# Transformer layer with paged attention, dilated window attention and gated FFN

A Trainium2 kernel in raw Bass, and a series of changes to it. Each change is traced through the code, then its result is given.

The kernel runs one transformer layer on a prompt of 256 tokens and 64 sample tokens, with the main fp32 matmul operands split into a high and a low F32R part. For the projections SP streams weight panels into `raw`, ACT writes `w_hi`, Vector writes `w_lo`, and PE runs one unit per 128 output columns, ordered by `raw_ld`, `hi_done`, `lo_done`, `unit_done` and `acc_free`. For the sample attention each of 8 batches has KPG = 23 pages of keys and values. Pool loads them into the three-slot rings `kraw` and `vraw`, ACT and Vector split them, and PE works on the keys of one batch while it applies the values of the batch before. SBUF tensors are placed by offset and may share bytes, and explicit semaphore counts order accesses across engines.

## The inputs

The reference program's inputs, by name, type and shape:

~~~text
x_prompt: float32 [1, 256, 2048]
x_sample: float32 [8, 8, 2048]
cache_fox_k: float32 [1, 160, 128, 8, 128]
cache_fox_v: float32 [1, 160, 128, 8, 128]
cache_fox_logf: float32 [1, 160, 128, 8]
page_table: int32 [8, 16]
cache_win1_k: float32 [1, 8, 128, 4, 128]
cache_win1_v: float32 [1, 8, 128, 4, 128]
cache_win2_k: float32 [1, 8, 512, 4, 128]
cache_win2_v: float32 [1, 8, 512, 4, 128]
cache_win3_k: float32 [1, 8, 2048, 4, 128]
cache_win3_v: float32 [1, 8, 2048, 4, 128]
rel_bias_table: float32 [32, 12]
norm_pre_mix: float32 [1, 2048]
norm_post_mix: float32 [1, 2048]
norm_pre_ffn: float32 [1, 2048]
norm_post_ffn: float32 [1, 2048]
w_in: float32 [1, 2048, 7688]
b_forget: float32 [1, 8]
w_gate: float32 [1, 2048, 4096]
b_gate: float32 [1, 4096]
w_o_fox: float32 [1, 1024, 2048]
w_o_dil: float32 [1, 512, 2048]
w_out: float32 [1, 2048, 2048]
w_gate_up: float32 [1, 2048, 11264]
w_down: float32 [1, 5632, 2048]
~~~

## The kernel

This version passes the check below. Parts that the changes do not touch are left out, as marked.

~~~python
from contextlib import ExitStack
import numpy as np
import concourse.bass as bass
from concourse import mybir
F32 = mybir.dt.float32
F32R = mybir.dt.float32r
U32 = mybir.dt.uint32
I32 = mybir.dt.int32
ALU = mybir.AluOpType
ACT = mybir.ActivationFunctionType
AX = mybir.AxisListType.X
P = 128
DM = 2048
KT = DM // P
SEQ, DB, DT = 256, 8, 8
NS = DB * DT
T = SEQ + NS
HD = 128
HF, HG, NG = 8, 4, 3
HDIL = HG * NG
NB = 32
DFF = 5632
FB = DFF // P
KQ = 11
PAST, PAGE = 2048, 128
NPG = PAST // PAGE
DIL = ((128, 1), (512, 4), (2048, 16))
SCALE = HD ** -0.5
EPS = 1e-6
NEG = -1e30
KO = HF + HG
NQ = HF + HDIL
KPG = NPG + 1 + 2 + 4
U_FQ, U_FK, U_FV = 0, 8, 16
U_DQ, U_DK, U_DV = 24, 36, 48
U_GATE = 60
U_O = U_GATE + 2 * KT
U_OUT = U_O + KT
U_UP = U_OUT + KT
U_DOWN = U_UP + 2 * FB
U_END = U_DOWN + 4 * KT
C_ID, C_REV, C_UP, C_LOW, C_CAUSAL, C_UPB, C_BLK, C_SEL, C_END = 0, 128, 256, 384, 512, 640, 704, 768, 864
def t5_bucket(dist):
    exact = NB // 2
    d = np.maximum(dist, 1).astype(np.float32)
    large = exact + (np.log(d / np.float32(exact)) / np.float32(np.log(2048 / exact)) * (NB - exact)).astype(np.int32)
    return np.where(dist < exact, dist, np.minimum(large, NB - 1))
# ... lines 48 to 79 left out
SPICK = NG * DT * (P + NS)
NPICK = SPICK + NG * 384
class Tally:
    def __init__(self, sem):
        self.sem, self.base, self.k, self.reg = sem, 0, 0, None
    def inc(self, ins):
        ins.then_inc(self.sem, 1)
        self.k += 1
    def value(self):
        return self.base + self.k if self.reg is None else self.reg + (self.base + self.k)
    def wait(self, eng):
        eng.wait_ge(self.sem, self.value())
    def enter(self, i, per):
        self.base += self.k
        self.k, self.reg, self.per = 0, i * per, per
    def leave(self, trips):
        assert self.k == self.per, (self.k, self.per)
        self.base += trips * self.per
        self.k, self.reg = 0, None
def build(nc, I, O, scratch):
    with ExitStack() as ctx:
        sem_names = []
        def sem(name):
            sem_names.append(name)
            return ctx.enter_context(nc.semaphore(name))
        at = {}
        def sb(name, shape, dt, offset):
            size = int(np.prod(shape[1:])) * 4
            assert offset + size <= 229368, name
            at[name] = (offset, offset + size)
            return nc.alloc_sbuf_tensor_at(name, shape, dt, offset=offset)
# ... lines 111 to 162 left out
        sbias = sb("sbias", [P, 96], F32, Y0 + 13856 + 0)
        nbias = sb("nbias", [NS, 96], F32, Y0 + 14240)
        gkeep = sb("gkeep", [NS, 8], F32, Y0 + 14624)
        Z = X0
        kraw = sb("kraw", [P, 3, 1024], F32, B0)
        vraw = sb("vraw", [P, 3, 1024], F32, B0 + 12288)
        kt_hi = sb("kt_hi", [P, 2, 1024], F32R, B0 + 24576)
        kt_lo = sb("kt_lo", [P, 2, 1024], F32R, B0 + 32768)
        v_hi = sb("v_hi", [P, 2, 1024], F32R, B0 + 40960)
        v_lo = sb("v_lo", [P, 2, 1024], F32R, B0 + 98304)
        fs = sb("fs", [64, PAST + NS], F32, B0 + 49152)
        pt = sb("pt", [P, NPG, P], F32R, B0 + 57600)
        pg = sb("pg", [P, 840], F32R, B0 + 65792)
        ds_ = sb("ds_", [32, NG * (P + NS)], F32, B0 + 69152)
        qf_hi = sb("qf_hi", [P, 576], F32R, B0 + 75552)
        qf_lo = sb("qf_lo", [P, 576], F32R, B0 + 77856)
        qd_hi = sb("qd_hi", [P, 1664], F32R, B0 + 80160)
        qd_lo = sb("qd_lo", [P, 1664], F32R, B0 + 86816)
        of = sb("of", [P, 1024], F32, B0 + 32768)
        od = sb("od", [64, 512], F32, B0 + 36864)
        pn = sb("pn", [NS, 160], F32, B0 + 97568)
        fm = sb("fm", [64, 16], F32, B0 + 98208)
        dm = sb("dm", [32, 4], F32, B0 + 98272)
        bx = sb("bx", [P, NPG, HF, DT], F32, B0 + 93472)
        sn_b = sb("sn_b", [NS, 160], F32, Y0 + 15040)
        sn = sb("sn", [NS, DB, NQ, DT], F32, Y0 + 4096)
        bk = sb("bk", [P, HF, DB, NPG], F32, Y0 + 9216)
        tab = sb("tab", [1, P], I32, Y0 + 13344)
        sel = sb("sel", [P, 96], F32, Y0 + 14656)
        blk = sb("blk", [NS, NS], F32, Z + 12832)
        lfp = sb("lfp", [P, 1024], F32, Z)
# ... lines 194 to 211 left out
        ps = ctx.enter_context(nc.psum_tensor("ps", [P, 8, 512], F32))
# ... lines 213 to 235 left out
            "tab_ld", "lfp_ld", "lft_t", "lft_ok", "lfs_ok", "bk_mm", "sn_mm", "pre_ok")]
        k_ld = [sem(f"k_ld{i}") for i in range(3)]
        v_ld = [sem(f"v_ld{i}") for i in range(3)]
        tr_a, tr_b = sem("tr_a"), sem("tr_b")
        kh_a, kh_b, kl_a, kl_b = sem("kh_a"), sem("kh_b"), sem("kl_a"), sem("kl_b")
        v_h, v_l = sem("v_h"), sem("v_l")
        bx_ok, qb_ok, sc_done, new_tr, s_out = sem("bx_ok"), sem("qb_ok"), sem("sc_done"), sem("new_tr"), sem("s_out")
        f_max, d_max, f_exp, d_exp, p_ok = sem("f_max"), sem("d_max"), sem("f_exp"), sem("d_exp"), sem("p_ok")
        p_tr, p_hi, p_lo = sem("p_tr"), sem("p_hi"), sem("p_lo")
        pv_done, o_done, of_ok, od_ok, o_tr, o_ev = [sem(x) for x in ("pv_done", "o_done", "of_ok", "od_ok", "o_tr", "o_ev")]
        g_sig = sem("g_sig")
        xT_ld, x1_st, sg_done, q_h, q_l, x1_ld = [sem(x) for x in ("xT_ld", "x1_st", "sg_done", "q_h", "q_l", "x1_ld")]
        y_tr, y_evd, y_eva, y_out, win_out = sem("y_tr"), sem("y_evd"), sem("y_eva"), sem("y_out"), sem("win_out")
        w_in, w_gate, w_out = I["w_in"][0], I["w_gate"][0], I["w_out"][0]
        w_up, w_down = I["w_gate_up"][0], I["w_down"][0]
        def kblocks(w):
            return w.rearrange("(k p) n -> p k n", p=P)
        V_PAGES = range(KPG)
        SLOT_LOADS = [8, 8, 7]
        def ring_back(s):
            return 3 if s >= 3 else (2, 2, 5)[s]
        def kt_back(s):
            return 2 if s >= 2 else (1, 3)[s]
        def wait_pos(eng, s, value):
            if not isinstance(value, int) or value > 0:
                eng.wait_ge(s, value)
        def page_loaded(b, s):
            return b * (16 * SLOT_LOADS[s % 3]) + 16 * (s // 3 + 1)
        def n_b(b, s):
            return b * (KPG - 1) + (s if s <= NPG else s - 1)
# ... lines 266 to 271 left out
        def strided(t, offset, dims):
            a = t[:]
            return bass.AP(a.tensor, a.offset + offset, [list(a.ap[0])] + [list(d) for d in dims])
        LAG = 2
# ... lines 276 to 288 left out
            def load_panel(slot, free, parts):
                wait_pos(sp, lo_done, free)
                for k0, src in parts:
                    sp.dma_start(raw[:, slot, k0:k0 + src.shape[1], :], src).then_inc(raw_ld[slot], 16)
            def cols_of(w, c, k0, k1):
                return kblocks(w)[:, k0:k1, bass.ds(c, 256)]
            def stream(u0, units, column):
                with sp.Fori(0, units // 4) as i:
                    for s in range(2):
                        w, c = column(i, s)
                        load_panel(s, i * 4 + (u0 + 2 * s - 2), [(0, cols_of(w, c, 0, 8)), (8, cols_of(w, c, 8, KT))])
# ... lines 300 to 330 left out
        def _(pool):
# ... lines 332 to 393 left out
            with pool.Fori(0, HG) as h:
                pool.wait_ge(pd_free, h + 1)
                pool.dma_start(d_h[:], scratch["hankel"][bass.ds(h, 1)].rearrange("o p g n -> (o p) g n")).then_inc(pd_h, 16)
                pool.tensor_copy(d_q[:], qg[:, :, bass.ds(h, 1), :].rearrange("p g o n -> p g (o n)")).then_inc(pd_q, 1)
                for g in range(NG):
# ... lines 399 to 410 left out
            pool.indirect_dma_start(lfp[:], None, I["cache_fox_logf"][0].rearrange("n t h -> n (t h)"),
                                    bass.IndirectOffsetOnAxis(ap=tcol[:, 0:1], axis=0)).then_inc(lfp_ld, 16)
            pool.wait_ge(acc_free, U_O + 2)
            pages = [I[f"cache_fox_{x}"][0].rearrange("n t h d -> n t (h d)") for x in "kv"]
            wins = [[I[f"cache_win{g + 1}_{x}"][0].rearrange("b (p r) h d -> b p (r h d)", p=P) for g in range(NG)] for x in "kv"]
            def load_page(kv, b, s):
                dst = (kraw, vraw)[kv][:, s % 3, :]
                done = (k_ld, v_ld)[kv][s % 3]
                n = b * KPG + s
                back = n - ring_back(s)
                if kv:
                    pool.wait_ge(pv_done, back + 4)
                else:
                    wait_pos(pool, tr_a, back + 1)
                    back_b = n_b(b, s - 3) + (s - 3 != NPG) if s >= 3 else n_b(b, 0) - (1, 0, 2)[s]
                    wait_pos(pool, tr_b, back_b)
                if s < NPG:
                    page = pool.value_load(tab[0:1, bass.ds(b * NPG + s, 1)], min_val=0, max_val=I["cache_fox_k"].shape[1] - 1)
                    pool.dma_start(dst, pages[kv][bass.ds(page, 1)].rearrange("o t c -> t (o c)")).then_inc(done, 16)
                    return
                g, c, width = (0, 0, 512) if s == NPG else (1, (s - NPG - 1) * 1024, 1024) if s <= NPG + 2 else (2, (s - NPG - 3) * 1024, 1024)
                pool.dma_start(dst[:, 0:width], wins[kv][g][bass.ds(b, 1), :, c:c + width].rearrange("o p c -> p (o c)")).then_inc(done, 16)
            def load_pages(kb, vb):
                if kb is not None:
                    wait_pos(pool, sc_done, kb * KPG - (KPG - NPG))
                    wait_pos(pool, new_tr, kb)
                    pool.tensor_copy(sn_b[:], sn[:, bass.ds(kb, 1)].rearrange("p o h q -> p (o h q)"))
                    pool.tensor_copy(bx[:].rearrange("p g h q -> p h g q"), bk[:, :, bass.ds(kb, 1), :].rearrange("p h o g -> p h (o g)")
                                     .unsqueeze(3).broadcast_to([P, HF, NPG, DT])).then_inc(bx_ok, 1)
                for n in range(KPG + LAG):
                    if kb is not None and n < KPG:
                        load_page(0, kb, n)
                    if vb is not None and n >= LAG:
                        load_page(1, vb, n - LAG)
            load_pages(0, None)
            with pool.Fori(1, DB) as b:
                load_pages(b, b - 1)
            load_pages(None, DB - 1)
            pool.wait_ge(acc_free, U_OUT + 2)
            pool.dma_start(xT[:], scratch["xT"].rearrange("k p t -> p k t")).then_inc(xT_ld, 16)
            pool.wait_ge(nrm_done, 8)
            pool.dma_start(scratch["x1T"].rearrange("k p t -> p k t"), xT[:]).then_inc(x1_st, 16)
            n_win = 0
            for b in range(DB):
                pool.wait_ge(unit_done, U_UP + 18 * b + 1)
                for g, (window, _) in enumerate(DIL):
                    for x in "kv":
                        src = I[f"cache_win{g + 1}_{x}"][0, b].rearrange("w h d -> (w h d)")[DT * HG * HD:]
                        dst = O[f"win{g + 1}_{x}_sample"][0, b].rearrange("w h d -> (w h d)")[:(window - DT) * HG * HD]
                        pool.dma_start(dst.rearrange("(p n) -> p n", p=P), src.rearrange("(p n) -> p n", p=P)).then_inc(win_out, 16)
                        n_win += 1
                if b == 6:
                    pool.wait_ge(q_l, 3)
                    pool.wait_ge(x1_st, 16)
                    pool.dma_start(x1T[:], scratch["x1T"].rearrange("k p t -> p k t")).then_inc(x1_ld, 16)
            for g, (window, _) in enumerate(DIL):
                for x in "kv":
                    dst = O[f"win{g + 1}_{x}_sample"][0].rearrange("b w h d -> b w (h d)")[:, window - DT:window, :]
                    src = scratch[x + "d"].rearrange("(b t) c -> b t c", t=DT)[:, :, 512 * g:512 * g + 512]
                    pool.dma_start(dst, src).then_inc(win_out, 16)
                    n_win += 1
            pool.wait_ge(win_out, 16 * n_win)
        @block.tensor
        def _(pe):
            def unit(u, bank, x_hi, x_lo, blocks, slot, extra=None):
                pe.wait_ge(lo_done, u + 1)
                pe.wait_ge(acc_free, u + 1)
                for (k0, k1, bk_, xh, xl) in [(0, blocks, bank, x_hi, x_lo)] + (extra or []):
                    for k in range(k0, k1):
# ... lines 480 to 482 left out
                        mm = pe.matmul(ps[:, bk_, 0:T], w_lo[:, slot, k, :], xh[:, x_k, :], start=False, stop=(k == k1 - 1))
                mm.then_inc(unit_done, 1)
            def sum_squares(n):
                for k in range(KT):
                    pe.wait_ge(sq_ready, KT * n + k + 1)
                    pe.matmul(ps[:, 7, 0:T], ones[:], sq[:, k % 2, :], start=(k == 0), stop=(k == KT - 1)).then_inc(ss_mm, 1)
# ... lines 489 to 617 left out
            with pe.Fori(0, 2 * KT // 4) as i:
                for k in range(4):
                    unit(i * 4 + (U_GATE + k), k, act_hi, act_lo, KT, k % 2)
            pe.wait_ge(acc_free, U_O + 2)
            def transposes(b, s):
                pe.wait_ge(k_ld[s % 3], page_loaded(b, s))
                wait_pos(pe, kl_a, b * KPG + s)
                for j in range(4):
                    mm = pe.transpose(ps[:, 2, P * j:P * j + P], kraw[:, s % 3, P * j:P * j + P], ident[:])
# ... lines 627 to 632 left out
            def scores(b, s):
                pe.wait_ge(kl_a, b * KPG + (s + 1))
                if s != NPG:
                    pe.wait_ge(kl_b, n_b(b, s) + 1)
                if s == 0:
                    pe.wait_ge(qb_ok, b + 1)
                    pe.wait_ge(bx_ok, b + 1)
                if s <= NPG and s % 4 == 0:
                    wait_pos(pe, s_out, b * 6 + (0, 0, 1, 2, 3)[s // 4])
                if s < NPG:
                    out = ps[0:64, 4 + s // 4 % 2, P * (s % 4):P * (s % 4) + P]
                    pe.matmul(out, bx[:, s].rearrange("p h q -> p (h q)"), ident[:], start=True, stop=False, **mmx)
                    for h in range(HF):
# ... lines 646 to 650 left out
                else:
                    for r, g, c, n in residues(s):
# ... lines 653 to 656 left out
                        for h in range(HG):
# ... lines 658 to 661 left out
                            mm = pe.matmul(out, qd_lo[:, q], hi, start=False, stop=(last and h == HG - 1), **mmx)
                mm.then_inc(sc_done, 1)
            def new_scores(b):
                pe.matmul(ps[0:64, 5, 0:NS], sn_b[:, 0:64], ident[0:NS, 0:NS], start=True, stop=True)
                for g in range(NG):
                    mm = pe.matmul(ps[0:32, 5, NS + NS * g:2 * NS + NS * g], sn_b[:, 64 + 32 * g:96 + 32 * g],
                                   ident[0:NS, 0:NS], start=True, stop=True)
                mm.then_inc(new_tr, 1)
            def turn_probs(b):
                for s in range(NPG):
# ... lines 672 to 675 left out
                    mm = pe.transpose(ps[0:NS, 0, 160 + 32 * g:192 + 32 * g], ds_[:, NG * P + NS * g:NG * P + NS * g + NS], ident[0:32, 0:32])
                mm.then_inc(p_tr, 1)
            def values(b, s):
                pe.wait_ge(v_l, b * KPG + (s + 1))
                if s == 0:
                    pe.wait_ge(p_lo, b + 1)
                for low_part, v in enumerate((v_hi[:, s % 2, :], v_lo[:, s % 2, :])):
                    if s < NPG:
                        for n in range(2):
                            mm = pe.matmul(ps[:, 6 + n, :], pt[:, s, :], v[:, 512 * n:512 * n + 512], start=(s == 0 and not low_part), stop=False, **mmx)
                    else:
                        for r, g, c, n in residues(s):
                            mm = pe.matmul(ps[0:64, 0, :], pg[:, 64 * n:64 * n + 64], v[:, 512 * r:512 * r + 512],
                                           start=(s == NPG and not low_part), stop=False, **mmx)
                mm.then_inc(pv_done, 1)
            def new_values(b):
# ... lines 692 to 694 left out
                for g in range(NG):
                    mm = pe.matmul(ps[0:32, 0, :], pn[:, 64 + 32 * g:96 + 32 * g], sV[:, HF + HG * g:HF + HG * g + HG, :].rearrange("p h d -> p (h d)"),
                                   start=False, stop=(g == NG - 1), **mmx)
                mm.then_inc(o_done, 1)
                pe.wait_ge(of_ok, b + 1)
                pe.wait_ge(od_ok, b + 1)
                pe.wait_ge(o_ev, b)
                for h in range(HF):
                    pe.matmul(ps[:, 1, 8 * h:8 * h + 8], of[:, P * h:P * h + P], sel[:, 8 * h:8 * h + 8], start=True, stop=True)
                for h in range(HG):
                    mm = pe.matmul(ps[:, 1, 64 + 8 * h:72 + 8 * h], od[:, P * h:P * h + P], sel[0:64, 64 + 8 * h:72 + 8 * h], start=True, stop=True)
                mm.then_inc(o_tr, 1)
            def sequence(kb, vb):
                for n in range(KPG + LAG):
                    if vb is not None and n == LAG - 1:
                        pe.wait_ge(p_ok, 2 * vb + 2)
                    if kb is not None and n < KPG:
                        transposes(kb, n)
                    if vb is not None and n == LAG - 1:
                        turn_probs(vb)
                    if kb is not None and n == NPG + 2:
                        pe.wait_ge(s_out, kb * 6 + 4)
                    if kb is not None and 1 <= n <= KPG:
                        scores(kb, n - 1)
                    if kb is not None and n == NPG + 2:
                        new_scores(kb)
                    if vb is not None and n >= LAG:
                        values(vb, n - LAG)
                if vb is not None:
                    new_values(vb)
# ... lines 725 to 727 left out
            sequence(None, DB - 1)
            pe.wait_ge(o_ev, DB)
            with pe.Fori(0, KT // 4) as i:
                for k in range(4):
                    unit(i * 4 + (U_O + k), k, o_hi, o_lo, HF, k % 2,
                         [(HF, HF + HG, 4 + k, o_hi[:, HF:, :], o_lo[:, HF:, :])])
            pe.wait_ge(acc_free, U_OUT + 2)
            with pe.Fori(0, KT // 4) as i:
                for k in range(4):
                    unit(i * 4 + (U_OUT + k), k, act_hi, act_lo, KT, k % 2)
            sum_squares(1)
            sum_squares(2)
            pe.wait_ge(nrm_done, 12)
            with pe.Fori(0, FB // 2) as i:
                for k in range(4):
                    unit(i * 4 + (U_UP + k), k, act_hi, act_lo, KT, k % 2)
            for kq in range(4):
                pe.wait_ge(q_l, kq + 1)
                xh, xl = (q_hi, q_lo) if kq % 2 == 0 else (a_hi, a_lo)
                with pe.Fori(0, KT // 4) as i:
                    for k in range(4):
                        unit(i * 4 + (U_DOWN + 16 * kq + k), k, xh, xl, KQ, k % 2)
            sum_squares(3)
            pe.wait_ge(nrm_done, 16)
            for n in range(12):
                t, q = divmod(n, 4)
# ... lines 754 to 760 left out
        def _(act):
            def split_hi(slot, pslot, landed, kt=KT):
                act.wait_ge(raw_ld[pslot], landed)
                act.activation(w_hi[:, slot, 0:kt, :], raw[:, pslot, 0:kt, P * slot:P * slot + P], ACT.Copy).then_inc(hi_done, 1)
            def step(u, k, trip_loads, kt=KT):
                act.wait_ge(unit_done, u + 1)
                if k < 2:
                    split_hi(k % 2, 1, trip_loads + 32, kt)
                else:
                    split_hi(k % 2, 0, trip_loads + 64, kt)
            def loads(u):
                return u * 8
            def squares(n, src):
                for k in range(KT):
                    m = KT * n + k
                    if m >= 2:
                        act.wait_ge(ss_mm, m - 1)
                    act.activation(sq[:, k % 2, :], src[:, k, :], ACT.Square).then_inc(sq_ready, 1)
            def root(n):
                act.wait_ge(rms_d, 2 * n + 1)
                act.activation(rstd[:], rstd[:], ACT.Sqrt).then_inc(rms_a, 1)
            def high_parts(n0, dst):
                for q in range(4):
                    act.wait_ge(nrm_ready, n0 + q + 1)
                    act.activation(dst[:, 4 * q:4 * q + 4, :], ntmp[:, q % 2], ACT.Copy).then_inc(nrm_hi, 1)
            for n in range(1, 12, 2):
                t, q = divmod(n, 4)
                rows = P if t < 2 else NS
                act.wait_ge(x_tr, n + 1)
                act.activation(xT0[:, 4 * q:4 * q + 4, t * P:t * P + rows],
                               ps[:, n % 4, 0:4 * rows].rearrange("p (k r) -> p k r", k=4), ACT.Copy).then_inc(x_eva, 1)
            act.wait_ge(x_evd, 6)
            act.wait_ge(x_eva, 6)
# ... lines 794 to 800 left out
            def nat_rows(kvn, c, pslot, to_k, h):
                act.wait_ge(nat_t, kvn + 3)
                tiles = ps[:, 4 + c, 0:SEQ].rearrange("p (t d) -> p t d", t=2)
                if to_k:
                    act.activation(k_stage[:, pslot, 0:2, P * c:P * c + P], tiles, ACT.Copy)
                    act.activation(k_stage[0:NS, pslot, 2, P * c:P * c + P], ps[0:NS, 4 + c, SEQ:384], ACT.Copy).then_inc(nat_ev, 1)
                else:
                    hp, hs = h
                    act.activation(pV[:, :, bass.ds(hp, 1), :].rearrange("p t o d -> p t (o d)"), tiles, ACT.Copy)
                    act.activation(sV[:, bass.ds(hs, 1), :].rearrange("p o d -> p (o d)"), ps[0:NS, 4 + c, SEQ:384], ACT.Copy).then_inc(nat_ev, 1)
            def qkv(u0, kv0, n, sv0, stored):
# ... lines 812 to 814 left out
                uk = u0 + n
                def trip(i, first_kind, second_kind):
                    for k in range(4):
                        step(i * 4 + (uk + k), k, i * 32 + loads(uk))
                        kind = first_kind if k < 2 else second_kind
                        if kind is None:
                            continue
                        j = i * 4 + (k - 2)
                        slot = 1 if k < 2 else 0
                        if kind == "k" and k % 2 == 0:
                            v = (i * 32 + (stored - 32)) if slot == 1 else (i * 32 + stored)
                            if not (isinstance(v, int) and v <= 0):
                                act.wait_ge(k_out[slot], v)
                        nat_rows(j + kv0, k % 2, slot, kind == "k", (j - n, j - n + sv0))
                kt, vt = n // 4, n // 4
                trip(0, None, "k")
                with act.Fori(1, kt) as i:
                    trip(i, "k", "k")
                trip(kt, "k", "v")
                with act.Fori(kt + 1, kt + vt) as i:
                    trip(i, "v", "v")
                for k in range(2):
                    j = 4 * (kt + vt) + k - 2
                    nat_rows(j + kv0, k % 2, 1, False, (j - n, j - n + sv0))
# ... lines 839 to 850 left out
            with act.Fori(0, HG) as h:
# ... lines 852 to 854 left out
                for g in range(NG):
# ... lines 856 to 858 left out
                    act.activation(d_pt[:], ps[:, 3 + g, 0:384], ACT.Copy).then_inc(pd_pc, 1)
            def gate_trip(i, last):
                for k in range(4):
                    if last and k >= 2:
                        act.wait_ge(unit_done, i * 4 + (U_GATE + k + 1))
                    else:
                        step(i * 4 + (U_GATE + k), k, i * 32 + loads(U_GATE))
                    act.wait_ge(acc_free, i * 4 + (U_GATE + k + 3))
                    g = gates[:, bass.ds(i * 4 + k, 1), :].rearrange("p o n -> p (o n)")
                    act.activation(g, g, ACT.Sigmoid).then_inc(g_sig, 1)
# ... lines 869 to 871 left out
            def values_hi(b, s):
                act.wait_ge(v_ld[s % 3], page_loaded(b, s))
                act.wait_ge(pv_done, b * KPG + (s + 2))
                act.activation(v_hi[:, s % 2, :], vraw[:, s % 3, :], ACT.Copy).then_inc(v_h, 1)
# ... lines 876 to 893 left out
            def fox_exp(b, j):
                act.wait_ge(f_max, b + 1)
                part = fs[:, 512 * j:min(512 * j + 512, PAST + NS)]
                act.activation(part, part, ACT.Exp, bias=fm[:, 5:6], accum_out=fm[:, 8 + j:9 + j]).then_inc(f_exp, 1)
            def probs_hi(b):
# ... lines 899 to 902 left out
                act.activation(strided(pg, 320, [[65, 8], [8, 4]]), ps[:, 0, 64:96].rearrange("p (h c) -> p c h", h=HG), ACT.Copy)
                act.activation(pn[:], ps[0:NS, 0, 96:256], ACT.Copy).then_inc(p_hi, 1)
            def sequence(kb, vb):
                for n in range(KPG + LAG):
                    if vb is not None and n >= LAG:
                        values_hi(vb, n - LAG)
                    if kb is not None:
                        if n in (5, 9, 13, 17):
                            scores_out(kb, n // 4 - 1)
                        if n == 19:
                            scores_out(kb, 5)
                        if n < KPG:
                            keys_hi(kb, n)
                        if n in EXP_AT:
                            for j in EXP_AT[n]:
                                fox_exp(kb, j)
                        if n == KPG:
                            scores_out(kb, 4)
                    if vb is not None and n == LAG - 1:
                        probs_hi(vb)
                if kb is not None:
                    act.wait_ge(d_max, kb + 1)
                    act.activation(ds_[:], ds_[:], ACT.Exp, bias=dm[:, 0:1], accum_out=dm[:, 1:2]).then_inc(d_exp, 1)
                if vb is not None:
                    act.wait_ge(o_done, vb + 1)
                    act.activation(of[:].rearrange("p (a n) -> p a n", a=2), ps[:, 6:8, :], ACT.Copy).then_inc(of_ok, 1)
            EXP_AT = {21: (0, 4), 22: (1,), 23: (2,), 24: (3,)}
            sequence(0, None)
            with act.Fori(1, DB) as b:
                sequence(b, b - 1)
            sequence(None, DB - 1)
            for k in range(2):
                split_hi(k, 0, loads(U_O) + 32, KO)
            with act.Fori(0, KT // 4 - 1) as i:
                for k in range(4):
                    step(i * 4 + (U_O + k), k, i * 32 + loads(U_O), KO)
            for k in range(4):
                step(U_OUT - 4 + k, k, loads(U_OUT - 4), KO if k < 2 else KT)
            with act.Fori(0, KT // 4) as i:
                for k in range(4):
                    step(i * 4 + (U_OUT + k), k, i * 32 + loads(U_OUT))
            act.wait_ge(acc_free, U_UP + 2)
            squares(1, outT)
            root(1)
            act.wait_ge(nrm_done, 8)
            squares(2, xT)
            root(2)
            high_parts(4, act_hi)
            act.wait_ge(x1_st, 16)
            with act.Fori(0, FB // 2) as i:
                for k in range(4):
                    step(i * 4 + (U_UP + k), k, i * 32 + loads(U_UP))
                    if k < 2:
                        act.activation(sig[:, k, :], ps[:, k, 0:T], ACT.Sigmoid).then_inc(sg_done, 1)
            def quarter_hi(kq):
                dst = a_hi if kq % 2 else q_hi
                act.activation(dst[:], hid[:, KQ * kq:KQ * kq + KQ, :], ACT.Copy).then_inc(q_h, 1)
            act.wait_ge(acc_free, U_DOWN + 2)
            quarter_hi(0)
# ... lines 962 to 985 left out
        def _(dve):
            ch = Tally(vchain)
            def link(ins):
                ch.inc(ins)
                ch.wait(dve)
            def split_lo(slot, pslot, u, kt=KT):
                dve.wait_ge(hi_done, u + 1)
                half = slot
                dve.tensor_tensor(w_lo[:, slot, 0:kt, :], raw[:, pslot, 0:kt, P * half:P * half + P],
                                  w_hi[:, slot, 0:kt, :].bitcast(F32), ALU.subtract).then_inc(lo_done, 1)
            def step(u, k, kt=KT):
                dve.wait_ge(unit_done, u + 1)
                split_lo(k % 2, 1 if k < 2 else 0, u + 2, kt)
            def rms(n):
                dve.wait_ge(ss_mm, KT * n + KT)
                dve.tensor_scalar(rstd[:], ps[:, 7, 0:T], 1.0 / DM, EPS, ALU.mult, ALU.add).then_inc(rms_d, 1)
                dve.wait_ge(rms_a, n + 1)
                dve.reciprocal(rstd[:], rstd[:]).then_inc(rms_d, 1)
                dve.wait_ge(rms_d, 2 * n + 2)
            def normed(dst, src, c, k):
                return dve.scalar_tensor_tensor(out=dst, in0=src, scalar=cols[:, c + k:c + k + 1], in1=rstd[:],
                                                op0=ALU.mult, op1=ALU.mult)
# ... lines 1008 to 1096 left out
            def normalise(parts, per_key):
                link(dve.reciprocal(stat[:, 4:6], stat[:, 2:4]))
                for n, x in enumerate(parts):
                    dve.tensor_scalar(x, x, stat[:, 4 + n:5 + n], None, ALU.mult).then_inc(per_key, 1)
            def out_parts(h, src, done):
                hi = o_hi[:, bass.ds(h, 1), 0:SEQ].rearrange("p o n -> p (o n)")
                lo = o_lo[:, bass.ds(h, 1), 0:SEQ].rearrange("p o n -> p (o n)")
                link(dve.tensor_copy(hi, src))
                dve.tensor_tensor(lo, src, hi.bitcast(F32), ALU.subtract).then_inc(done, 1)
# ... lines 1106 to 1150 left out
            for n in range(2):
                ins = dve.tensor_copy(bk[:, 4 * n:4 * n + 4].rearrange("p h b g -> p (h b g)"), ps[:, 2 + n, :])
            ins.then_inc(pre_ok, 1)
            dve.wait_ge(pre_ok, 1)
            def gate_trip(i, last):
                for k in range(4):
                    if last and k >= 2:
                        dve.wait_ge(unit_done, i * 4 + (U_GATE + k + 1))
                    else:
                        step(i * 4 + (U_GATE + k), k)
                    dve.tensor_scalar(gates[:, bass.ds(i * 4 + k, 1), :].rearrange("p o n -> p (o n)"), ps[:, k, 0:T],
                                      cols[:, bass.ds(i * 4 + (k + 64), 1)], None, ALU.add).then_inc(acc_free, 1)
            with dve.Fori(0, 2 * KT // 4 - 1) as i:
                gate_trip(i, False)
            gate_trip(2 * KT // 4 - 1, True)
            link(dve.memset(of[:], 0.0))
            for t in (qf_hi[:], qf_lo[:], qd_hi[:, 0:832], qd_hi[:, 832:], qd_lo[:, 0:832], qd_lo[:, 832:], pg[:]):
                ins = dve.tensor_copy(t, of[:, 0:t.shape[1]])
            link(ins)
            def queries(b):
                wait_pos(dve, sc_done, b * KPG)
                now = bass.ds(b * DT, DT)
                groups = [sT[:, HF + HG * g:HF + HG * g + HG, now] for g in range(NG)]
                places = [(lambda t: strided(t, 0, [[72, HF], [1, DT]]), sT[:, 0:HF, now], (qf_hi, qf_lo)),
                          (lambda t: strided(t, 0, [[40, HG], [1, DT]]), groups[0], (qd_hi, qd_lo)),
                          (lambda t: strided(t, 128, [[129, 4], [40, HG], [4, 2]]), groups[1].rearrange("p h (r c) -> p c h r", r=2), (qd_hi, qd_lo)),
                          (lambda t: strided(t, 640, [[129, DT], [40, HG]]), groups[2].rearrange("p h c -> p c h"), (qd_hi, qd_lo))]
                for view, q, (hi, lo) in places:
                    ins = dve.tensor_copy(view(hi), q)
                link(ins)
                for view, q, (hi, lo) in places:
                    ins = dve.tensor_tensor(view(lo), q, view(hi).bitcast(F32), ALU.subtract)
                ins.then_inc(qb_ok, 1)
            def values_lo(b, s):
                dve.wait_ge(v_h, b * KPG + (s + 1))
                dve.tensor_tensor(v_lo[:, s % 2, :], vraw[:, s % 3, :], v_hi[:, s % 2, :].bitcast(F32), ALU.subtract).then_inc(v_l, 1)
            def keys_lo(b, s):
                dve.wait_ge(kh_a, b * KPG + (s + 1))
                dve.tensor_tensor(kt_lo[:, s % 2, 0:512], ps[:, 2, :], kt_hi[:, s % 2, 0:512].bitcast(F32), ALU.subtract).then_inc(kl_a, 1)
                if s != NPG:
                    dve.wait_ge(kh_b, n_b(b, s) + 1)
                    dve.tensor_tensor(kt_lo[:, s % 2, 512:1024], ps[:, 3, :], kt_hi[:, s % 2, 512:1024].bitcast(F32), ALU.subtract).then_inc(kl_b, 1)
            def fox_max(b, j):
                dve.wait_ge(s_out, b * 6 + (j + 1))
                ins = dve.tensor_reduce(fm[:, j:j + 1], fs[:, 512 * j:min(512 * j + 512, PAST + NS)], AX, ALU.max)
                if j == 4:
                    link(ins)
                    dve.tensor_reduce(fm[:, 5:6], fm[:, 0:5], AX, ALU.max, negate=True).then_inc(f_max, 1)
            def softmax_end(b):
                dve.wait_ge(s_out, b * 6 + 6)
                dve.tensor_reduce(dm[:, 0:1], ds_[:], AX, ALU.max, negate=True).then_inc(d_max, 1)
                dve.wait_ge(f_exp, b * 5 + 5)
                link(dve.tensor_reduce(fm[:, 6:7], fm[:, 8:13], AX, ALU.add))
                link(dve.reciprocal(fm[:, 7:8], fm[:, 6:7]))
                dve.tensor_scalar(fs[:], fs[:], fm[:, 7:8], None, ALU.mult).then_inc(p_ok, 1)
                dve.wait_ge(d_exp, b + 1)
                link(dve.reciprocal(dm[:, 2:3], dm[:, 1:2]))
                dve.tensor_scalar(ds_[:], ds_[:], dm[:, 2:3], None, ALU.mult).then_inc(p_ok, 1)
            def probs_lo(b):
                dve.wait_ge(p_hi, b + 1)
                dve.tensor_tensor(pt[:, :, 64:128], ps[:, 6:8, :].rearrange("p a (s c) -> p (a s) c", c=64), pt[:, :, 0:64].bitcast(F32), ALU.subtract)
                dve.tensor_tensor(pg[:, 32:64], ps[:, 0, 0:32], pg[:, 0:32].bitcast(F32), ALU.subtract)
                for at_, dims, src in ((64, [[65, 4], [8, 4], [4, 2]], ps[:, 0, 32:64].rearrange("p (h r c) -> p c h r", h=HG, r=2)),
                                       (320, [[65, 8], [8, 4]], ps[:, 0, 64:96].rearrange("p (h c) -> p c h", h=HG))):
                    ins = dve.tensor_tensor(strided(pg, at_ + 32, dims), src, strided(pg, at_, dims).bitcast(F32), ALU.subtract)
                ins.then_inc(p_lo, 1)
            def take_out(b):
                dve.wait_ge(o_done, b + 1)
                dve.tensor_copy(od[:], ps[0:64, 0, :]).then_inc(od_ok, 1)
                dve.wait_ge(o_tr, b + 1)
                x = ps[:, 1, 0:96].rearrange("p (h q) -> p h q", q=DT)
                hi = o_hi[:, :, bass.ds(b * DT + SEQ, DT)]
                lo = o_lo[:, :, bass.ds(b * DT + SEQ, DT)]
                link(dve.tensor_copy(hi, x))
                dve.tensor_tensor(lo, x, hi.bitcast(F32), ALU.subtract).then_inc(o_ev, 1)
            def sequence(kb, vb):
                if kb is not None:
                    queries(kb)
                for n in range(KPG + LAG):
                    if vb is not None and n >= LAG:
                        values_lo(vb, n - LAG)
                    if kb is not None and n < KPG:
                        keys_lo(kb, n)
                        if n in (6, 10, 14, 18, 20):
                            fox_max(kb, (6, 10, 14, 18, 20).index(n))
                    if vb is not None and n == LAG - 1:
                        probs_lo(vb)
                if kb is not None:
                    softmax_end(kb)
                if vb is not None:
                    take_out(vb)
            sequence(0, None)
            with dve.Fori(1, DB) as b:
                ch.enter(b - 1, 6)
                sequence(b, b - 1)
            ch.leave(DB - 1)
            sequence(None, DB - 1)
            dve.wait_ge(g_sig, 2 * KT)
            for k in range(2):
                split_lo(k, 0, U_O + k, KO)
            def merge_trip(i, last):
                for k in range(4):
                    e1 = i * 4 + k
                    step(i * 4 + (U_O + k), k, KT if last and k >= 2 else KO)
                    a1, a2 = mtmp[:, k % 2, 0, :], mtmp[:, k % 2, 1, :]
                    one = lambda x, n: x[:, bass.ds(n, 1), :].rearrange("p o n -> p (o n)")
                    dve.tensor_tensor(a1, ps[:, k, 0:T], one(gates, e1), ALU.mult)
                    link(dve.tensor_tensor(a2, ps[:, 4 + k, 0:T], one(gates, e1 + KT), ALU.mult))
                    link(dve.tensor_tensor(a1, a1, a2, ALU.add))
                    link(dve.tensor_copy(one(act_hi, e1), a1))
                    dve.tensor_tensor(one(act_lo, e1), a1, one(act_hi, e1).bitcast(F32), ALU.subtract).then_inc(acc_free, 1)
            with dve.Fori(0, KT // 4 - 1) as i:
                ch.enter(i, 12)
                merge_trip(i, False)
            ch.leave(KT // 4 - 1)
            merge_trip(KT // 4 - 1, True)
            with dve.Fori(0, KT // 4) as i:
                for k in range(4):
                    step(i * 4 + (U_OUT + k), k)
                    dve.tensor_copy(outT[:, bass.ds(i * 4 + k, 1), :].rearrange("p o n -> p (o n)"), ps[:, k, 0:T]).then_inc(acc_free, 1)
            def add_normed(n, src, c, dst):
                rms(n)
                for k in range(KT):
                    ins = normed(src[:, k, :], src[:, k, :], c, k)
                link(ins)
                for q in range(4):
                    b4 = slice(4 * q, 4 * q + 4)
                    dve.tensor_tensor(dst[:, b4, :], dst[:, b4, :], src[:, b4, :], ALU.add).then_inc(nrm_done, 1)
                dve.wait_ge(nrm_done, 4 * n + 4)
            dve.wait_ge(xT_ld, 16)
            add_normed(1, outT, 16, xT)
            rms(2)
            norm_split(4, xT, 32, 8)
            dve.wait_ge(x1_st, 16)
            with dve.Fori(0, FB // 2) as i:
                for k in range(4):
# ... lines 1287 to 1290 left out
                    else:
                        dve.wait_ge(acc_free, i * 4 + (U_UP + k + 1))
                        dve.tensor_tensor(hid[:, bass.ds(i * 2 + (k - 2), 1), :].rearrange("p o n -> p (o n)"),
                                          ps[:, k, 0:T], gs[:, k - 2, :], ALU.mult).then_inc(acc_free, 1)
            def quarter_lo(kq):
                hi, lo = (a_hi, a_lo) if kq % 2 else (q_hi, q_lo)
                dve.wait_ge(q_h, kq + 1)
                dve.tensor_tensor(lo[:], hid[:, KQ * kq:KQ * kq + KQ, :], hi[:].bitcast(F32), ALU.subtract).then_inc(q_l, 1)
            def down_out(u, kq, e, k):
                dst = yacc[:, bass.ds(e, 1), :].rearrange("p o n -> p (o n)")
                if kq == 0:
                    dve.tensor_copy(dst, ps[:, k, 0:T]).then_inc(acc_free, 1)
                else:
                    dve.tensor_tensor(dst, dst, ps[:, k, 0:T], ALU.add).then_inc(acc_free, 1)
            dve.wait_ge(acc_free, U_DOWN + 2)
            quarter_lo(0)
# ... lines 1307 to 1332 left out
_INS = ['x_prompt', 'x_sample', 'cache_fox_k', 'cache_fox_v', 'cache_fox_logf', 'page_table',
# ... lines 1334 to 1336 left out
_OUTS = ([('y_prompt', (1, SEQ, DM)), ('y_sample', (DB, DT, DM)),
# ... lines 1338 to 1341 left out
_SCRATCH = {'xT': (KT, P, T), 'x1T': (KT, P, T), 'rvec': (HG, NG, 384),
            'hankel': (HG, P, NG, SEQ), 'kd': (NS, HDIL * HD), 'vd': (NS, HDIL * HD)}
def kernel(**inputs):
# ... lines 1345 to 1348 left out
    for name in _INS + ['shape_consts', 'bucket_picks']:
# ... lines 1350 to 1352 left out
        ins[name] = nc.dram_tensor(f"in_{name}", a.shape, mybir.dt.from_np(a.dtype), kind="ExternalInput").ap()
    for name, shape in _OUTS:
        outs[name] = nc.dram_tensor(f"out_{name}", shape, F32, kind="ExternalOutput").ap()
    for name, shape in _SCRATCH.items():
        scratch[name] = nc.dram_tensor(f"scratch_{name}", shape, F32, kind="Internal").ap()
# ... lines 1358 to 1361 left out
~~~

## The check

Each version is built for the chip and then run in the instruction-level simulator with its race detector on. The run must end, and the outputs must be finite and agree with the reference within bounds. A version can fail by a data race (a PSUM bank conflict among them), a semaphore race, a deadlock, NaN or inf, wrong values, a read of memory that it has not written, or a refusal by the build. The simulator fills memory that was never written with NaN and refuses most reads of bytes that still belong to an earlier tile.

## Change 1, to the kernel above

~~~diff
--- before.py
+++ after.py
@@ -418,7 +418,9 @@
                 done = (k_ld, v_ld)[kv][s % 3]
                 n = b * KPG + s
                 back = n - ring_back(s)
-                if kv:
+                if kv and s >= 3:
+                    pool.wait_ge(v_l, back + 1)
+                elif kv:
                     pool.wait_ge(pv_done, back + 4)
                 else:
                     wait_pos(pool, tr_a, back + 1)
@@ -698,7 +700,6 @@
                 mm.then_inc(o_done, 1)
                 pe.wait_ge(of_ok, b + 1)
                 pe.wait_ge(od_ok, b + 1)
-                pe.wait_ge(o_ev, b)
                 for h in range(HF):
                     pe.matmul(ps[:, 1, 8 * h:8 * h + 8], of[:, P * h:P * h + P], sel[:, 8 * h:8 * h + 8], start=True, stop=True)
                 for h in range(HG):
@@ -770,9 +771,11 @@
                     split_hi(k % 2, 0, trip_loads + 64, kt)
             def loads(u):
                 return u * 8
-            def squares(n, src):
+            def squares(n, src, by_quarter=None):
                 for k in range(KT):
                     m = KT * n + k
+                    if by_quarter is not None and k % 4 == 0:
+                        act.wait_ge(nrm_done, by_quarter + k // 4 + 1)
                     if m >= 2:
                         act.wait_ge(ss_mm, m - 1)
                     act.activation(sq[:, k % 2, :], src[:, k, :], ACT.Square).then_inc(sq_ready, 1)
@@ -828,8 +831,11 @@
                         nat_rows(j + kv0, k % 2, slot, kind == "k", (j - n, j - n + sv0))
                 kt, vt = n // 4, n // 4
                 trip(0, None, "k")
-                with act.Fori(1, kt) as i:
-                    trip(i, "k", "k")
+                if kt == 2:
+                    trip(1, "k", "k")
+                else:
+                    with act.Fori(1, kt) as i:
+                        trip(i, "k", "k")
                 trip(kt, "k", "v")
                 with act.Fori(kt + 1, kt + vt) as i:
                     trip(i, "v", "v")
@@ -944,8 +950,7 @@
             act.wait_ge(acc_free, U_UP + 2)
             squares(1, outT)
             root(1)
-            act.wait_ge(nrm_done, 8)
-            squares(2, xT)
+            squares(2, xT, 4)
             root(2)
             high_parts(4, act_hi)
             act.wait_ge(x1_st, 16)
@@ -1270,10 +1275,10 @@
                     dve.tensor_copy(outT[:, bass.ds(i * 4 + k, 1), :].rearrange("p o n -> p (o n)"), ps[:, k, 0:T]).then_inc(acc_free, 1)
             def add_normed(n, src, c, dst):
                 rms(n)
-                for k in range(KT):
-                    ins = normed(src[:, k, :], src[:, k, :], c, k)
-                link(ins)
                 for q in range(4):
+                    for k in range(4 * q, 4 * q + 4):
+                        ins = normed(src[:, k, :], src[:, k, :], c, k)
+                    link(ins)
                     b4 = slice(4 * q, 4 * q + 4)
                     dve.tensor_tensor(dst[:, b4, :], dst[:, b4, :], src[:, b4, :], ALU.add).then_inc(nrm_done, 1)
                 dve.wait_ge(nrm_done, 4 * n + 4)
~~~

The change frees `vraw` slots on `v_l` for s >= 3, drops the PE wait on `o_ev`, runs the third norm's `squares` by quarter, and unrolls a one-trip loop. Two things are to be checked: whether `v_l` at `back + 1` implies every read of the refilled `vraw` slot has ended, and whether `take_out`'s reads of PSUM bank 1 end before the next batch's matmuls write it.

KPG is 23, so page (b, s) has index n = 23b + s, and for s >= 3 `ring_back` names page n - 3, the slot's last user. `values_lo` raises `v_l` once per page, so `back + 1` is the count that page n - 3 leaves. That subtract reads `vraw[:, s % 3, :]` only after its page's `v_h`, which ACT raises when its copy out of the slot completes. PE reads `v_hi` and `v_lo`. Both readers of the slot have ended.

For batch b + 1 PE writes bank 1 after `od_ok` reaches b + 2. `take_out(b + 1)` raises it with a Vector copy that stands at least 23 `values_lo` subtracts behind the two reads of `ps[:, 1, 0:96]` in `take_out(b)`. The Trainium skill's PSUM page calls VectorE's queue strict FIFO, so those reads are over.

The quarters hold too: `squares(2, xT, 4)` awaits `nrm_done` 5 to 8, one count per added quarter, and 5 follows the read of bank 7 in `rms(1)`.

Verdict: it passes the check.

Result: the version passed the check.

## Change 2, on top of change 1

~~~diff
--- before.py
+++ after.py
@@ -452,19 +452,24 @@
             pool.dma_start(xT[:], scratch["xT"].rearrange("k p t -> p k t")).then_inc(xT_ld, 16)
             pool.wait_ge(nrm_done, 8)
             pool.dma_start(scratch["x1T"].rearrange("k p t -> p k t"), xT[:]).then_inc(x1_st, 16)
-            n_win = 0
-            for b in range(DB):
-                pool.wait_ge(unit_done, U_UP + 18 * b + 1)
-                for g, (window, _) in enumerate(DIL):
-                    for x in "kv":
-                        src = I[f"cache_win{g + 1}_{x}"][0, b].rearrange("w h d -> (w h d)")[DT * HG * HD:]
-                        dst = O[f"win{g + 1}_{x}_sample"][0, b].rearrange("w h d -> (w h d)")[:(window - DT) * HG * HD]
-                        pool.dma_start(dst.rearrange("(p n) -> p n", p=P), src.rearrange("(p n) -> p n", p=P)).then_inc(win_out, 16)
-                        n_win += 1
-                if b == 6:
-                    pool.wait_ge(q_l, 3)
-                    pool.wait_ge(x1_st, 16)
-                    pool.dma_start(x1T[:], scratch["x1T"].rearrange("k p t -> p k t")).then_inc(x1_ld, 16)
+            def copy_piece(b, g, x, n, rows):
+                size = rows * HG * HD
+                src = I[f"cache_win{g + 1}_{x}"][0].rearrange("b w h d -> b (w h d)")[bass.ds(b, 1), DT * HG * HD + n * size:DT * HG * HD + (n + 1) * size]
+                dst = O[f"win{g + 1}_{x}_sample"][0].rearrange("b w h d -> b (w h d)")[bass.ds(b, 1), n * size:(n + 1) * size]
+                pool.dma_start(dst.rearrange("o (p n) -> (o p) n", p=P), src.rearrange("o (p n) -> (o p) n", p=P)).then_inc(win_out, 16)
+            pieces = [(g, x, n, (w - DT) // (1, 2, 8)[g]) for g, (w, _) in enumerate(DIL) for n in range((1, 2, 8)[g]) for x in "kv"]
+            n_win = DB * len(pieces)
+            def copy_windows(b):
+                for m, (g, x, n, rows) in enumerate(pieces):
+                    if m == 0 or m * 18 // len(pieces) != (m - 1) * 18 // len(pieces):
+                        pool.wait_ge(unit_done, b * 18 + (U_UP + 1 + m * 18 // len(pieces)))
+                    copy_piece(b, g, x, n, rows)
+            with pool.Fori(0, DB - 1) as b:
+                copy_windows(b)
+            pool.wait_ge(q_l, 3)
+            pool.wait_ge(x1_st, 16)
+            pool.dma_start(x1T[:], scratch["x1T"].rearrange("k p t -> p k t")).then_inc(x1_ld, 16)
+            copy_windows(DB - 1)
             for g, (window, _) in enumerate(DIL):
                 for x in "kv":
                     dst = O[f"win{g + 1}_{x}_sample"][0].rearrange("b w h d -> b w (h d)")[:, window - DT:window, :]
~~~

The change splits the window copies into pieces, issues them from a Pool loop over batches paced by `unit_done`, and places the `x1T` load before the last batch. Two things are to be checked: whether the `pieces` cover each window's copied range exactly once, with `n_win` counting them all, and whether every `unit_done` value awaited is reached without work that Pool issues later.

`pieces` has 1, 2 and 8 parts for windows 128, 512 and 2048, each for "k" and "v": 22 per batch. The rows are 120, 504 // 2 = 252 and 2040 // 8 = 255, so the parts tile w - 8 rows exactly. `copy_piece` writes elements n * size to (n + 1) * size from the same range shifted by DT rows, and size / 128 is 480, 1008 or 1020. `n_win` starts at 8 * 22 = 176 and the tail loop adds 6. At 16 per DMA, `win_out` reaches the awaited 16 * 182.

m * 18 // 22 runs from 0 to 17. The loop's last wait, at b = 6, is for U_UP + 126, which is U_DOWN + 38, and batch 7 ends at U_UP + 144, below U_END = U_UP + 152. Each unit awaits `lo_done` and `acc_free`, and from U_DOWN on its quarter's `q_l`. Vector raises these in `split_lo`, in its reads of each unit's bank (`down_out` from U_DOWN on) and in `quarter_lo`, behind `hi_done`, `unit_done` and `q_h` from ACT and PE. These counts come from other engines, so the units advance while Pool waits, and the `x1T` load can follow the loop.

Verdict: it passes the check.

Result: the version passed the check.

## Change 3, to the kernel above

~~~diff
--- before.py
+++ after.py
@@ -166,10 +166,10 @@
         Z = X0
         kraw = sb("kraw", [P, 3, 1024], F32, B0)
         vraw = sb("vraw", [P, 3, 1024], F32, B0 + 12288)
+        v_lo = sb("v_lo", [P, 3, 1024], F32R, B0 + 12288)
         kt_hi = sb("kt_hi", [P, 2, 1024], F32R, B0 + 24576)
         kt_lo = sb("kt_lo", [P, 2, 1024], F32R, B0 + 32768)
         v_hi = sb("v_hi", [P, 2, 1024], F32R, B0 + 40960)
-        v_lo = sb("v_lo", [P, 2, 1024], F32R, B0 + 98304)
         fs = sb("fs", [64, PAST + NS], F32, B0 + 49152)
         pt = sb("pt", [P, NPG, P], F32R, B0 + 57600)
         pg = sb("pg", [P, 840], F32R, B0 + 65792)
@@ -178,13 +178,13 @@
         qf_lo = sb("qf_lo", [P, 576], F32R, B0 + 77856)
         qd_hi = sb("qd_hi", [P, 1664], F32R, B0 + 80160)
         qd_lo = sb("qd_lo", [P, 1664], F32R, B0 + 86816)
-        of = sb("of", [P, 1024], F32, B0 + 32768)
-        od = sb("od", [64, 512], F32, B0 + 36864)
-        pn = sb("pn", [NS, 160], F32, B0 + 97568)
-        fm = sb("fm", [64, 16], F32, B0 + 98208)
-        dm = sb("dm", [32, 4], F32, B0 + 98272)
-        bx = sb("bx", [P, NPG, HF, DT], F32, B0 + 93472)
-        sn_b = sb("sn_b", [NS, 160], F32, Y0 + 15040)
+        of = sb("of", [P, 1024], F32, B0 + 93472)
+        od = sb("od", [64, 512], F32, B0 + 97568)
+        pn = sb("pn", [NS, 160], F32, B0 + 99616)
+        fm = sb("fm", [64, 16], F32, B0 + 100256)
+        dm = sb("dm", [32, 4], F32, B0 + 100320)
+        bx = sb("bx", [P, NPG, HF, DT], F32, B0 + 100352)
+        sn_b = sb("sn_b", [NS, 160], F32, B0 + 104448)
         sn = sb("sn", [NS, DB, NQ, DT], F32, Y0 + 4096)
         bk = sb("bk", [P, HF, DB, NPG], F32, Y0 + 9216)
         tab = sb("tab", [1, P], I32, Y0 + 13344)
@@ -679,7 +679,7 @@
                 pe.wait_ge(v_l, b * KPG + (s + 1))
                 if s == 0:
                     pe.wait_ge(p_lo, b + 1)
-                for low_part, v in enumerate((v_hi[:, s % 2, :], v_lo[:, s % 2, :])):
+                for low_part, v in enumerate((v_hi[:, s % 2, :], v_lo[:, s % 3, :])):
                     if s < NPG:
                         for n in range(2):
                             mm = pe.matmul(ps[:, 6 + n, :], pt[:, s, :], v[:, 512 * n:512 * n + 512], start=(s == 0 and not low_part), stop=False, **mmx)
@@ -1163,9 +1163,8 @@
             with dve.Fori(0, 2 * KT // 4 - 1) as i:
                 gate_trip(i, False)
             gate_trip(2 * KT // 4 - 1, True)
-            link(dve.memset(of[:], 0.0))
-            for t in (qf_hi[:], qf_lo[:], qd_hi[:, 0:832], qd_hi[:, 832:], qd_lo[:, 0:832], qd_lo[:, 832:], pg[:]):
-                ins = dve.tensor_copy(t, of[:, 0:t.shape[1]])
+            for t in (qf_hi, qf_lo, qd_hi, qd_lo, pg):
+                ins = dve.memset(t[:].bitcast(F32), 0.0)
             link(ins)
             def queries(b):
                 wait_pos(dve, sc_done, b * KPG)
@@ -1183,7 +1182,7 @@
                 ins.then_inc(qb_ok, 1)
             def values_lo(b, s):
                 dve.wait_ge(v_h, b * KPG + (s + 1))
-                dve.tensor_tensor(v_lo[:, s % 2, :], vraw[:, s % 3, :], v_hi[:, s % 2, :].bitcast(F32), ALU.subtract).then_inc(v_l, 1)
+                dve.tensor_tensor(v_lo[:, s % 3, :], vraw[:, s % 3, :], v_hi[:, s % 2, :].bitcast(F32), ALU.subtract).then_inc(v_l, 1)
             def keys_lo(b, s):
                 dve.wait_ge(kh_a, b * KPG + (s + 1))
                 dve.tensor_tensor(kt_lo[:, s % 2, 0:512], ps[:, 2, :], kt_hi[:, s % 2, 0:512].bitcast(F32), ALU.subtract).then_inc(kl_a, 1)
~~~

The change lays a three-slot `v_lo` over `vraw`, moves `of`, `od`, `pn`, `fm`, `dm`, `bx` and `sn_b`, and zeroes the query buffers and `pg` by direct memsets. Two things are to be checked: whether each `v_lo` slot survives until `values` has read it, before `load_page` refills `vraw`, and whether memsets through `bitcast(F32)` are valid producers for buffers that F32R matmuls read.

Page n's load waits for `pv_done` at `back + 4`, where `back` is the slot's previous page. `values_hi` uses the same offset, n + 2 for page n - 2, so this is the count that page's matmuls leave. `values` reads slot s % 3, which `values_lo` wrote, so every low part survives until it is used. The memsets store 0.0 through a float32 view of the same bytes, and all-zero bits are zero in F32R as well. The first place holds, and at the second the values are right.

What decides is page NPG = 16. There `load_page` has width 512 and fills only `dst[:, 0:512]` of slot 16 % 3 = 1. The slot's previous page is 13, and `values_lo(0, 13)` wrote all 1024 columns of `v_lo[:, 1, :]` over the raw values. `values_hi(0, 16)` then copies all of `vraw[:, s % 3, :]`, and columns 512 to 1023 still belong to `v_lo`.

The simulator refuses that read. A chip would not be harmed, since the kernel above also leaves stale numbers of page 13 in that half.

Verdict: it reads memory that it has not written, or goes out of bounds.

Result: the version read memory that it had not written, or went out of bounds.

~~~text
RuntimeError: Attempt to read data for sbuf tensor vraw_100 (id: 57) accessed memory that's potentially conflicting with
  - v_lo_101 (line 110, 
~~~

## Change 4, on top of change 2

~~~diff
--- before.py
+++ after.py
@@ -418,9 +418,7 @@
                 done = (k_ld, v_ld)[kv][s % 3]
                 n = b * KPG + s
                 back = n - ring_back(s)
-                if kv and s >= 3:
-                    pool.wait_ge(v_l, back + 1)
-                elif kv:
+                if kv:
                     pool.wait_ge(pv_done, back + 4)
                 else:
                     wait_pos(pool, tr_a, back + 1)
@@ -461,8 +459,8 @@
             n_win = DB * len(pieces)
             def copy_windows(b):
                 for m, (g, x, n, rows) in enumerate(pieces):
-                    if m == 0 or m * 18 // len(pieces) != (m - 1) * 18 // len(pieces):
-                        pool.wait_ge(unit_done, b * 18 + (U_UP + 1 + m * 18 // len(pieces)))
+                    pool.wait_ge(lo_done, b * 18 + (U_UP + 1 + m * 18 // len(pieces)))
+                    pool.wait_ge(unit_done, b * 18 + (U_UP + 1 + m * 18 // len(pieces)))
                     copy_piece(b, g, x, n, rows)
             with pool.Fori(0, DB - 1) as b:
                 copy_windows(b)
~~~

The change returns all `vraw` loads to waiting on `pv_done` and puts a `lo_done` and a `unit_done` wait before every window piece. Two things are to be checked: whether `pv_done` at `back + 4` implies all reads of the refilled `vraw` slot have ended, and whether every `lo_done` value awaited in `copy_windows` is reached without work that Pool issues later.

For s >= 2 `values_hi` refills `v_hi[:, s % 2, :]` for page n once `pv_done` is n + 2, the count at which page n - 2, the last user there, is through. So page p leaves p + 4, and `back + 4` belongs to page `back`. With KPG = 23, the last user of a `vraw` slot is 3 pages back for s >= 3. For s = 0, 1 and 2 it is page 21, 22 or 20 of the batch before, which is 2, 2 or 5 back, as `ring_back` says. That page's matmuls waited for its `v_l`, raised after Vector read `vraw`, which itself followed ACT's `v_h`. Both reads have ended.

Unit u awaits `lo_done` at u + 1 before it raises `unit_done` to u + 1. Pool's two waits name the same count, so the first asks nothing beyond the second. The counts end at U_UP + 126 for b = 6 and U_UP + 144 for batch 7, below U_END = U_UP + 152. `split_lo` follows ACT's `hi_done`, ACT follows `raw_ld`, and SP's `load_panel` feeds that, so Pool's later DMAs gate nothing here.

Verdict: it passes the check.

Result: the version passed the check.

## Change 5, to the kernel above

~~~diff
--- before.py
+++ after.py
@@ -166,10 +166,10 @@
         Z = X0
         kraw = sb("kraw", [P, 3, 1024], F32, B0)
         vraw = sb("vraw", [P, 3, 1024], F32, B0 + 12288)
+        v_lo = sb("v_lo", [P, 3, 1024], F32R, B0 + 12288)
         kt_hi = sb("kt_hi", [P, 2, 1024], F32R, B0 + 24576)
         kt_lo = sb("kt_lo", [P, 2, 1024], F32R, B0 + 32768)
         v_hi = sb("v_hi", [P, 2, 1024], F32R, B0 + 40960)
-        v_lo = sb("v_lo", [P, 2, 1024], F32R, B0 + 98304)
         fs = sb("fs", [64, PAST + NS], F32, B0 + 49152)
         pt = sb("pt", [P, NPG, P], F32R, B0 + 57600)
         pg = sb("pg", [P, 840], F32R, B0 + 65792)
@@ -178,13 +178,13 @@
         qf_lo = sb("qf_lo", [P, 576], F32R, B0 + 77856)
         qd_hi = sb("qd_hi", [P, 1664], F32R, B0 + 80160)
         qd_lo = sb("qd_lo", [P, 1664], F32R, B0 + 86816)
-        of = sb("of", [P, 1024], F32, B0 + 32768)
-        od = sb("od", [64, 512], F32, B0 + 36864)
-        pn = sb("pn", [NS, 160], F32, B0 + 97568)
-        fm = sb("fm", [64, 16], F32, B0 + 98208)
-        dm = sb("dm", [32, 4], F32, B0 + 98272)
-        bx = sb("bx", [P, NPG, HF, DT], F32, B0 + 93472)
-        sn_b = sb("sn_b", [NS, 160], F32, Y0 + 15040)
+        of = sb("of", [P, 1024], F32, B0 + 93472)
+        od = sb("od", [64, 512], F32, B0 + 97568)
+        pn = sb("pn", [NS, 160], F32, B0 + 99616)
+        fm = sb("fm", [64, 16], F32, B0 + 100256)
+        dm = sb("dm", [32, 4], F32, B0 + 100320)
+        bx = sb("bx", [P, NPG, HF, DT], F32, B0 + 100352)
+        sn_b = sb("sn_b", [NS, 160], F32, B0 + 104448)
         sn = sb("sn", [NS, DB, NQ, DT], F32, Y0 + 4096)
         bk = sb("bk", [P, HF, DB, NPG], F32, Y0 + 9216)
         tab = sb("tab", [1, P], I32, Y0 + 13344)
@@ -1163,9 +1163,8 @@
             with dve.Fori(0, 2 * KT // 4 - 1) as i:
                 gate_trip(i, False)
             gate_trip(2 * KT // 4 - 1, True)
-            link(dve.memset(of[:], 0.0))
-            for t in (qf_hi[:], qf_lo[:], qd_hi[:, 0:832], qd_hi[:, 832:], qd_lo[:, 0:832], qd_lo[:, 832:], pg[:]):
-                ins = dve.tensor_copy(t, of[:, 0:t.shape[1]])
+            for t in (qf_hi, qf_lo, qd_hi, qd_lo, pg):
+                ins = dve.memset(t[:].bitcast(F32), 0.0)
             link(ins)
             def queries(b):
                 wait_pos(dve, sc_done, b * KPG)
@@ -1183,7 +1182,7 @@
                 ins.then_inc(qb_ok, 1)
             def values_lo(b, s):
                 dve.wait_ge(v_h, b * KPG + (s + 1))
-                dve.tensor_tensor(v_lo[:, s % 2, :], vraw[:, s % 3, :], v_hi[:, s % 2, :].bitcast(F32), ALU.subtract).then_inc(v_l, 1)
+                dve.tensor_tensor(v_lo[:, s % 3, :], vraw[:, s % 3, :], v_hi[:, s % 2, :].bitcast(F32), ALU.subtract).then_inc(v_l, 1)
             def keys_lo(b, s):
                 dve.wait_ge(kh_a, b * KPG + (s + 1))
                 dve.tensor_tensor(kt_lo[:, s % 2, 0:512], ps[:, 2, :], kt_hi[:, s % 2, 0:512].bitcast(F32), ALU.subtract).then_inc(kl_a, 1)
~~~

The change lays a three-slot `v_lo` over `vraw`, has `values_lo` write slot `s % 3`, moves several attention buffers, and zeroes the query buffers and `pg` by direct memsets. Two things are to be checked: whether `values` reads for each page the `v_lo` slot that `values_lo` wrote, and whether memsets through `bitcast(F32)` are valid producers for buffers that F32R matmuls read.

`values_lo` writes page s to `v_lo[:, s % 3, :]`, while `values` still takes `v_lo[:, s % 2, :]`. Pages 0 and 1 agree, but page 2 is written to slot 2 and read from slot 0. Slot 0 of `v_lo` is also slot 0 of `vraw`, both at B0 + 12288. In batch 0, page 3's load into it waits for `pv_done` at 0 + 4, and `values_hi(0, 2)` waits for the same 4, so the slot is handed back before page 2 is even split. The load does not await page 2's matmuls. Its DMA writes `vraw[:, 0, :]`, and the low-part matmul reads through `v_lo` bytes that belong to `vraw`. Bytes not yet refilled are page 0's low part, just as wrong on a chip.

The memsets store 0.0 through a float32 view, and zero bits are zero in F32R, so the values there are right.

A second fault lies at page 16: its load fills 512 columns and `values_hi` reads 1024, half of them last written as `v_lo`. Page 2 comes fourteen pages earlier.

Verdict: it reads memory that it has not written, or goes out of bounds.

Result: the version read memory that it had not written, or went out of bounds.

~~~text
RuntimeError: Attempt to read data for sbuf tensor v_lo_101 (id: 58) accessed memory that's potentially conflicting with
  - vraw_100 (line 110, 
~~~
